# A change to a kernel

A Trainium2 kernel in raw Bass. Each change is traced through the code before it is run; then its result is given, and at the end why.

## The inputs

From the reference program:

~~~python
D_MODEL = 2048
BATCH = 1
SEQ = 256
DEPTH = 1
NSA_HEADS = 16
NSA_KV_GROUPS = 4
NSA_HEAD_DIM = 128
CMP_BLOCK = 32
CMP_STRIDE = 16
SEL_BLOCK = 64
SEL_TOPK = 16
WINDOW = 512
Q_BLOCK = 128
ROPE_THETA = 10000.0
FORCED_SCORE = 1.0e4
SSM_EXPAND = 2
SSM_D_INNER = SSM_EXPAND * D_MODEL
SSM_HEAD_DIM = 64
SSM_HEADS = SSM_D_INNER // SSM_HEAD_DIM
SSM_GROUPS = 8
SSM_STATE = 128
CONV_WIDTH = 4
SSD_CHUNK = 128
XBC_W = SSM_D_INNER + 2 * SSM_GROUPS * SSM_STATE
D_FF = 4 * D_MODEL
EPS = 1e-6
NEG_INF = -1e30
TINY = 1e-30
Q_W = NSA_HEADS * NSA_HEAD_DIM
KV_W = NSA_KV_GROUPS * NSA_HEAD_DIM
NSA_GATE_W = 3 * NSA_HEADS
IN_SIZES = (Q_W, KV_W, KV_W, KV_W, KV_W, KV_W, KV_W, NSA_GATE_W,
            SSM_D_INNER, XBC_W, SSM_HEADS, 2 * D_MODEL)
IN_W = sum(IN_SIZES)
kernel_name = "nsa_mamba2_gated_hybrid_block"
~~~

The reference program's inputs, by name, type and shape:

~~~text
x: float32 [1, 256, 2048]
positions: int32 [1, 256]
norm_mix_w: float32 [1, 2048]
w_in: float32 [1, 2048, 19568]
cmp_pos_k: float32 [1, 32, 128]
cmp_pos_v: float32 [1, 32, 128]
cmp_k_w1: float32 [1, 4096, 128]
cmp_k_w2: float32 [1, 128, 128]
cmp_v_w1: float32 [1, 4096, 128]
cmp_v_w2: float32 [1, 128, 128]
conv_w: float32 [1, 4, 6144]
conv_b: float32 [1, 6144]
dt_bias: float32 [1, 64]
a_log: float32 [1, 64]
ssm_d: float32 [1, 64]
ssm_norm_w: float32 [1, 4096]
w_proj_nsa: float32 [1, 2048, 2048]
w_proj_ssm: float32 [1, 4096, 2048]
w_out: float32 [1, 2048, 2048]
norm_mlp_w: float32 [1, 2048]
w_up: float32 [1, 2048, 8192]
w_down: float32 [1, 8192, 2048]
norm_final_w: float32 [2048]
~~~

## The kernel

This version passes the check below. Parts that the changes do not touch are left out, as marked.

~~~python
from contextlib import ExitStack
import numpy as np
import concourse.bass as bass
from concourse import mybir
F32 = mybir.dt.float32
F32R = mybir.dt.float32r
BF16 = mybir.dt.bfloat16
I32 = mybir.dt.int32
ALU = mybir.AluOpType
ACT = mybir.ActivationFunctionType
AX = mybir.AxisListType
ds = bass.ds
P = 128
S = 256
# ... lines 15 to 17 left out
NG = 4
# ... lines 19 to 26 left out
SH = 64
DI = 4096
XBCW = DI + 2 * SG * P
NC = 512
KT = 16
# ... lines 32 to 40 left out
CN1, CSN, CN2, CCB, CCW, CPK, CPV = 0, 16, 48, 64, 112, 304, 336
C_SMALL, C_KC, C_VC, C_KS, C_VS, C_KW, C_VW, C_AT = 0, 1, 2, 3, 4, 5, 6, 7
# ... lines 43 to 45 left out
C_PB1 = C_L1 + 8
# ... lines 47 to 51 left out
E_U, E_KC, E_VC, E_KS, E_KW, E_AT = 0, 4, 5, 6, 7, 8
# ... lines 53 to 68 left out
def build(nc, a, out):
    ctx = ExitStack()
    with ctx:
        def sb(name, shape, dt=F32, c=ctx):
            return c.enter_context(nc.sbuf_tensor(name, shape, dt))
        def sem(name):
            return ctx.enter_context(nc.semaphore(name))
        acc = [[ctx.enter_context(nc.psum_tensor(f"acc{i}{t}", [P, NC], F32)) for t in range(2)] for i in range(2)]
        TR = [ctx.enter_context(nc.psum_tensor(f"tr{b}", [P, NC], F32)) for b in range(2)]
        X6 = ctx.enter_context(nc.psum_tensor("x6", [P, NC], F32))
        X7 = ctx.enter_context(nc.psum_tensor("x7", [P, NC], F32))
# ... lines 80 to 82 left out
        LAh = sb("LAh", [P, KT, S], F32R)
        LAl = sb("LAl", [P, KT, S], F32R)
        LBh = sb("LBh", [P, KT, S], F32R)
        LBl = sb("LBl", [P, KT, S], F32R)
        GA = sb("GA", [P, 2, D])
        GB = sb("GB", [P, 2, D])
        BCT = sb("BCT", [P, KT, S])
        H = BCT[:, :, :].rearrange("p a b -> p (a b)").rearrange("p (t n) -> p t n", t=2)
        XR = sb("XR", [P, 2, NC])
        Y = sb("Y", [P, 2, NC])
# ... lines 93 to 99 stand in the diff
        DST = sb("DST", [P, SH])
        EA1 = sb("EA1", [P, SH])
        DBC = sb("DBC", [P, SH])
        CWs = sb("CWs", [P, 5, 4])
        SS = sb("SS", [P, 16])
        SS2 = sb("SS2", [P, 2, 4])
        VV = sb("VV", [P, 4])
        RSX = sb("RSX", [P, 4])
# ... lines 108 to 113 stand in the diff
        s_mm = sem("group_multiplied")
        s_acc = sem("chunk_evacuated")
        s_xa = sem("act_half_evacuated")
# ... lines 117 to 128 left out
        s_ss = sem("squares_summed")
# ... lines 130 to 136 left out
        s_dts = sem("dt_steps_dve")
        s_dta = sem("dt_steps_act")
        s_acs = sem("cumulative_sums")
# ... lines 140 to 154 left out
        s_xs = sem("conv_output_ready")
        s_pg = sem("scan_operands_staged")
        s_xd = sem("scan_inputs_ready")
# ... lines 158 to 165 stand in the diff
        s_stc = sem("state_copied")
        s_y0 = sem("first_chunk_product")
        s_y0d = sem("first_chunk_read")
        s_ey = sem("second_chunk_products")
# ... lines 170 to 172 left out
        s_e3 = sem("y_transposed")
        s_e3a = sem("y_read_by_act")
        s_e3d = sem("y_read_by_dve")
# ... lines 176 to 183 left out
        def load_chunk(sp, C, w, k0, c0, n=NC, extra=None):
# ... lines 185 to 191 left out
        def split_hi(act, C, j):
# ... lines 193 to 200 left out
            act.activation(hi[:, sl, :, 0:n], raw[:, sl, :, 0:n], ACT.Copy).then_inc(s_hi, 1)
        def split_lo(dve, C, j):
# ... lines 203 to 205 left out
            dve.tensor_tensor(lo[:, sl, :, 0:n], raw[:, sl, :, 0:n], hi[:, sl, :, 0:n].bitcast(F32),
                              ALU.subtract).then_inc(s_lo, 1)
        def slots(eng, split, C, n, hooks, last=False):
            for s in range(n):
                g = s + LEAD
                if not (last and g >= n):
                    split(eng, C + g // 8, g % 8)
                for h in hooks.get(s, ()):
                    h()
        def mm_chunk(pe, C, par, Lh, Ll, hooks, s0=0, need=None, n=NC):
            if not (isinstance(C, int) and C < 2):
                pe.wait_ge(s_acc, C - 1)
            for j in range(8):
                for (se, v) in (need or {}).get(j, ()):
                    pe.wait_ge(se, v)
                mm_group(pe, 8 * C + j, par, j, Lh, Ll, n)
                for h in hooks.get(s0 + j, ()):
                    h()
# ... lines 224 to 242 left out
        def pe_turn(pe, e, src, ready=(), banks=None, sm=None):
            if banks is None:
                pe_event(pe, e, ready)
            else:
                for (se, v) in ready:
                    pe.wait_ge(se, v)
            for b in range(2):
                for ct in (2 * b, 2 * b + 1):
                    for t in range(2):
                        x = pe.transpose((banks or TR)[b][:, (ct % 2) * S + t * P:(ct % 2) * S + (t + 1) * P],
                                         src[:, t, ct * P:(ct + 1) * P], identf[:, :])
                x.then_inc(sm or s_tr, 1)
        def act_split_t(act, e, Lh, k0, wc=None, banks=None, sm=None, done=None):
            for b in range(2):
                act.wait_ge(sm or s_tr, 2 * e + b + 1)
                for c in range(2):
                    ct = 2 * b + c
                    o = Lh[:, k0 + ct, :] if isinstance(k0, int) else Lh[:, ds(k0 + ct, 1), :]
                    src = (banks or TR)[b][:, c * S:(c + 1) * S]
                    if not isinstance(k0, int):
                        src = src.unsqueeze(1)
                    x = act.activation(o, src, ACT.Copy, scale=wc[:, ct:ct + 1] if wc is not None else 1.0)
                x.then_inc(done or s_tra, 1)
        def dve_split_t(dve, e, Lh, Ll, k0, wc=None, banks=None, sa=None, done=None):
            for b in range(2):
                dve.wait_ge(sa or s_tra, 2 * e + b + 1)
                for c in range(2):
                    ct = 2 * b + c
                    dyn = not isinstance(k0, int)
                    o = Ll[:, ds(k0 + ct, 1), :] if dyn else Ll[:, k0 + ct, :]
                    h = Lh[:, ds(k0 + ct, 1), :] if dyn else Lh[:, k0 + ct, :]
                    src = (banks or TR)[b][:, c * S:(c + 1) * S]
                    if dyn:
                        src = src.unsqueeze(1)
                    if wc is None:
                        x = dve.tensor_tensor(o, src, h.bitcast(F32), ALU.subtract)
                    else:
                        x = dve.scalar_tensor_tensor(o, src, wc[:, ct:ct + 1], h.bitcast(F32), ALU.mult, ALU.subtract)
            x.then_inc(done or s_trd, 1)
        XCT = sb("XCT", [P, 8, S])
        XC = XCT[:, 0:4, :]
# ... lines 284 to 296 left out
        KV = view(NG * S, "p (g s) -> p g s", g=NG)
# ... lines 298 to 300 left out
        W2 = view(2 * HD, "p (n d) -> p n d", n=2)
        ROWS = view(3 * SH, "p (n h) -> p n h", n=3)
        SM = view(2 * SMALL, "p (t n) -> p t n", t=2)
# ... lines 304 to 309 stand in the diff
            return GB[:, t, D - NC + b * S:D - NC + (b + r1 - r0) * S]
        def V_(t, b):
            return V3[:, 2 * t + b, :] if t + b < 2 else GA[:, 1, D - NC:D]
        VCB = GA[0:NCMP, 0, D - NC:D].rearrange("p (g d) -> p g d", g=NG)
        flat_y = Y[:, :, :].rearrange("p t n -> p (t n)")
# ... lines 315 to 336 left out
        def key_cols(b, g):
            return KG[:, g:g + 2, :, b * P:(b + 1) * P]
        post = ExitStack()
# ... lines 340 to 352 stand in the diff
        CBB = flat_th[:, 0:3 * P].rearrange("p (n l) -> p n l", n=3)
# ... lines 354 to 359 stand in the diff
            last = {12: 11, 13: 11}
            return {last.get(s, s): h for s, h in hooks.items()}
        def heads4(x):
            return x.rearrange("p (h d) -> p h d", h=4)
# ... lines 364 to 367 left out
        SMT = Y[0:SMALL, 1, 0:S]
# ... lines 369 to 420 left out
        def _(pool):
            def rms(n, width, o):
                pool.wait_ge(s_ss, n)
# ... lines 424 to 448 left out
            small = [
# ... lines 450 to 459 left out
                (DBC[:, :], a["ssm_d"].partition_broadcast(P)),
# ... lines 461 to 469 left out
            for n, w in enumerate(("cmp_k_w1", "cmp_v_w1")):
                for q in range(4):
                    pool.wait_ge(s_lo, 8 * n + 2 * q + 6)
                    i0, i1 = CMP // 4 * q, CMP // 4 * (q + 1)
                    pool.dma_start(w1v[n][:, :, :].rearrange("p t n -> p (t n)").rearrange("p (i h) -> p i h", i=CMP)[:, i0:i1, :],
# ... lines 475 to 480 stand in the diff
                pool.tensor_copy(CWs[:, 0:4, :], taps[:, :, ds(tile, 4)]).then_inc(s_cw, 1)
                pool.tensor_copy(CWs[:, 4, :], COLS[:, ds(tile + CCB, 4)]).then_inc(s_cw, 1)
            pool.wait_ge(s_kcr, 2)
            pool.wait_ge(s_vcd, 1)
            pool.wait_ge(s_acc, C_AT)
            with pool.Fori(0, NG) as i:
# ... lines 487 to 490 left out
                for kt in range(2):
                    for b in range(2):
                        pool.tensor_copy(VSs[:, kt, b, :], V_(kt, b)[:, ds(HD * i, HD)]).then_inc(s_stage, 1)
                pool.tensor_copy(VCs[0:NCMP, :].unsqueeze(1), VCB[:, ds(i, 1), :]).then_inc(s_stage, 1)
# ... lines 495 to 513 stand in the diff
                    pool.tensor_tensor(heads8(XD[:, t, :]), heads8(XTOK[:, t, :]),
                                       DBC[:, ds(8 * g, 8)].unsqueeze(2).broadcast_to([P, 8, SH]),
# ... lines 516 to 542 stand in the diff
            pool.dma_start(GA[:, 0, :], a["norm_final_w"].partition_broadcast(P)).then_inc(s_wf, 16)
            for n, o in ((1, RS[:, 2:4]), (2, RS[:, 0:2])):
                pool.wait_ge(s_v, n)
                pool.tensor_tensor(o, VV[:, 0:2], mhalf[:, 0:2], ALU.pow).then_inc(s_pow, 1)
        @block.tensor
        def _(pe):
            pe.wait_ge(s_const, 1)
            pe.wait_ge(s_nw, 16)
            pe.transpose(X6[:, 0:16], NAT[0:16, 4, :], identf[0:16, 0:16]).then_inc(s_colp, 1)
            for n in range(4):
                free = [(s_tra, 2 * n - 2), (s_trd, n - 1)] if n > 1 else []
                pe_turn(pe, E_U + n, GA[:, :, NC * n:NC * (n + 1)], [(s_x[n], 16)] + free, banks=UB[n % 2], sm=s_tr)
# ... lines 555 to 577 left out
            def cumsum():
                pe.wait_ge(s_dts, 2)
                da = DA[:, :, :].rearrange("p t h -> p (t h)")
                pe.wait_ge(s_colc, 2)
                pe.matmul(X6[:, 0:P], tri[:, :], da, start=True, stop=True)
                pe.matmul(X6[:, P:2 * P], ones[:, :], da, start=True, stop=True).then_inc(s_acs, 1)
# ... lines 584 to 591 left out
            def compress_k2():
                pe.wait_ge(s_hs, 1)
                pe.wait_ge(s_w2, 32)
                pe.wait_ge(s_dts, 3)
                pe.matmul(X6[0:NG * NCMP, 0:HD], HS[:, :], W2[:, 0, :], start=True, stop=True).then_inc(s_hid, 1)
            def compress_k3():
                pe.wait_ge(s_kcr, 1)
                n = NG * NCMP
                pe.transpose(X6[:, P:P + n], KCN[:, 0, :], identf[0:n, 0:n]).then_inc(s_hid, 1)
            def compress_v2():
                pe.wait_ge(s_hs, 2)
                pe.wait_ge(s_kcr, 2)
                for g in range(NG):
                    x = pe.matmul(X6[0:NCMP, HD * g:HD * (g + 1)], HS[:, NCMP * g:NCMP * (g + 1)], W2[:, 1, :],
# ... lines 606 to 612 stand in the diff
                                             4: [compress_k3], 6: [lambda: compress(1)]})
            mm_chunk(pe, C_VS, 0, LAh, LAl, {0: [compress_v2],
                                             2: [lambda: pe_turn(pe, E_KS, Y, [(s_rope, 1)])]})
            mm_chunk(pe, C_KW, 1, LAh, LAl, {})
            mm_chunk(pe, C_VW, 0, LAh, LAl, {2: [lambda: pe_turn(pe, E_KW, Y, [(s_rope, 2)])]})
            def scores(i, r, e):
# ... lines 619 to 624 left out
                for b in range(2):
                    pe.matmul(X6[:, b * S + P:b * S + S], identb[:, :], maskq[:, :], start=(b == 0), stop=False,
# ... lines 627 to 637 left out
            def turn_probs(i, r, e):
                pe_event(pe, e, [(s_p, 4 * i + r + 1)])
                for b in range(2):
# ... lines 641 to 643 left out
                    pe.transpose(TR[b][:, 384:512], PC[:, b, :], identf[:, :]).then_inc(s_tr, 1)
# ... lines 645 to 654 left out
            for i in range(0, NG):
                C, e = C_AT + 4 * i, E_AT + PER_AT * i
                hooks = {SL_Q: [lambda: pe_turn(pe, e + EQ, Y, [(s_rope, i + 3)])],
                         SL_BC: [lambda: pe_turn(pe, e + EBC, XR, [(s_acc, C + 2)])]}
# ... lines 659 to 664 left out
                for k in range(4):
                    mm_chunk(pe, C + k, (C_AT + k) % 2, LAh, LAl,
                             {s - 8 * k: v for s, v in hooks.items() if s // 8 == k})
            for i in range(0, 2):
# ... lines 669 to 711 stand in the diff
                    for ct in range(4):
                        x = pe.transpose(TR[t][:, ct * P:(ct + 1) * P], XC[:, ct, t * P:(t + 1) * P], identf[:, :])
                    x.then_inc(s_tr, 1)
            def scan_iteration(C, par, e, m, g=None):
                hooks = scan_hooks(g) if g is not None else {}
                hooks[8] = hooks.get(8, []) + [lambda: pe_turn(pe, e, XR, [(s_acc, C + 1)])]
                hooks[15] = [lambda: turn_back(e + 1, m)]
                for k in range(2):
                    mm_chunk(pe, C + k, (par + k) % 2, LAh, LAl, {s - 8 * k: v for s, v in hooks.items() if s // 8 == k})
# ... lines 721 to 723 left out
            for i in range(0, 2):
                for k in range(2):
                    mm_chunk(pe, C_PB1 + 2 * i + k, (C_PB1 + k) % 2, LBh, LBl, {}, need={0: [(s_e3d, 5)]})
# ... lines 727 to 730 left out
            pe.wait_ge(s_acc, C_PB2 - 1)
            for s, (c, j) in enumerate(PAIR):
                if s == 6:
                    pe.wait_ge(s_acc, C_PB2)
                if s == 12:
                    pe.wait_ge(s_e3d, 9)
# ... lines 737 to 756 left out
        def _(act):
# ... lines 758 to 760 left out
            def copy_t(e, o):
                act.wait_ge(s_tr, 2 * e + 1)
                act.activation(o, TR[0][:, :].rearrange("p (a s) -> p a s", a=2) if len(o.shape) == 3 else
                               TR[0][:, :].rearrange("p (a k n) -> p a k n", a=2, k=2), ACT.Copy).then_inc(s_tra, 2)
# ... lines 765 to 771 left out
            def squares_of_x(t):
                for n in range(4):
                    act.wait_ge(s_x[n], 16)
                act.activation(XCT[:, :, :].rearrange("p a s -> p (a s)"), GA[:, t, :], ACT.Square,
                               accum_out=SS[:, t:t + 1])
                act.drain().then_inc(s_ss, 1)
# ... lines 778 to 782 left out
            def copy_small():
                act.wait_ge(s_mm, 8)
                act.activation(SMT[:, :], acc[0][0][0:SMALL, 0:S], ACT.Copy).then_inc(s_smt, 1)
            def gates_dt():
                act.wait_ge(s_rx, 1)
                act.wait_ge(s_smt, 2)
                act.activation(SM[:, 0, :], acc[0][1][:, 0:SMALL], ACT.Copy, scale=RSX[:, 0:1]).then_inc(s_xa, 1)
                act.wait_ge(s_acc, 1)
                act.activation(SM[:, :, 0:3 * NH], SM[:, :, 0:3 * NH], ACT.Tanh, scale=0.5).then_inc(s_dta, 1)
                act.wait_ge(s_small, 16 * N_SMALL)
                act.activation(ROWS[:, 1, :], ROWS[:, 1, :], ACT.Exp).then_inc(s_dta, 1)
            def softplus():
                act.wait_ge(s_dts, 1)
# ... lines 796 to 804 stand in the diff
            def hidden(n, cnt):
                act.wait_ge(s_hid, cnt)
# ... lines 807 to 813 stand in the diff
            slots(act, split_hi, C_VS, 8, {2: [lambda: copy_t(E_KS, key_cols(0, 0))],
                                           7: [lambda: take(C_VS, 0, V_(0, 0))]})
            slots(act, split_hi, C_KW, 8, {7: [lambda: take(C_KW, 1, XR[:, 0, :])]})
            slots(act, split_hi, C_VW, 8, {2: [lambda: copy_t(E_KW, key_cols(1, 0))],
                                           7: [lambda: take(C_VW, 0, V_(0, 1))]})
            def exps(n):
                act.wait_ge(s_nm, n + 1)
                for k in range(4):
                    b = k % 2
                    o = PB[:, S * b:S * (b + 1)] if k < 2 else PB[:, 512 + P * b:512 + P * (b + 1)]
                    src = X6[:, S * b:S * (b + 1)] if k < 2 else X7[:, P * b:P * (b + 1)]
                    act.activation(o, src, ACT.Exp, scale=SCALE, bias=NM[:, k:k + 1], accum_out=SUM[:, k:k + 1])
                act.activation(EC[:, :, :], SCB[:, :, :], ACT.Exp).then_inc(s_ex, 1)
            def copy_probs(e):
                act.wait_ge(s_tr, 2 * e + 1)
                act.activation(PTS[:, 0, :], TR[0][:, :], ACT.Copy).then_inc(s_tra, 2)
            def head_out(h, e):
                act.wait_ge(s_tr, 2 * e + 2)
                act.activation(LBh[:, ds(h, 1), :], TR[0][:, 0:S].unsqueeze(1), ACT.Copy).then_inc(s_tra, 2)
# ... lines 833 to 845 left out
            def conv_tanh(m):
                act.wait_ge(s_cvp, m + 2)
                act.activation(TH[:, :, :], XC[:, :, :], ACT.Tanh).then_inc(s_ct, 1)
            def gate_first(C, par, G, c0):
                take(C, par, G[:, 0, ds(c0, NC)], func=ACT.Tanh, scale=RSX[:, 2:3])
            def gate_second(C, G, c0):
                act.wait_ge(s_acc, C + 1)
                act.activation(G[:, 1, ds(c0, NC)], G[:, 1, ds(c0, NC)], ACT.Tanh, scale=0.5).then_inc(s_gt, 1)
            act.drain().then_inc(s_ex, 1)
            with act.Fori(0, NG) as i:
# ... lines 856 to 871 left out
                slots(act, split_hi, C, 32, hk)
            with act.Fori(0, 2) as i:
                slots(act, split_hi, C_PA + 2 * i, 16, {})
            def take_z(C, par, t):
                take(C, par, ZR[:, 0, :])
                act.wait_ge(s_acc, C + 1)
                act.activation(ZT[:, :, :], ZR[:, :, :], ACT.Tanh, scale=0.5).then_inc(s_zt, 1)
            def token_rows(e):
# ... lines 880 to 905 stand in the diff
                hk[8] = [lambda: conv(e, m)]
                hk[12] = hk.get(12, []) + [lambda: conv_tanh(m)]
                hk[15] = [lambda: take_z(C + 1, (par + 1) % 2, m), lambda: token_rows(e + 1)]
                slots(act, split_hi, C, 16, hk)
# ... lines 910 to 912 left out
            with act.Fori(0, 2) as i:
                slots(act, split_hi, C_PB1 + 2 * i, 16, {})
# ... lines 915 to 917 left out
            hk[15] = [lambda: act_split_t(act, E_PB2, LAh, 0)]
            slots(act, split_hi, C_PB2, 16, hk)
            for n in range(2, 4):
                slots(act, split_hi, C_PB2 + n, 8, {2: [lambda: act_split_t(act, E_PB2 + n - 1, LAh, 4 * n - 4)]})
            def residual_squares(C, n):
                act.wait_ge(s_acc, C + 1)
                for t in range(2):
                    act.activation(XC[:, 2 * t:2 * t + 2, :].rearrange("p a s -> p (a s)"), H[:, t, NC * n:NC * (n + 1)],
                                   ACT.Square, accum_out=SS2[:, t, n:n + 1]).then_inc(s_ss, 1)
# ... lines 927 to 947 left out
            for n in range(2):
                cols = slice(D // 2 * n, D // 2 * (n + 1))
                act.activation(GB[:, 0, cols], GB[:, 0, cols], ACT.Copy, scale=RS[:, 0:1]).then_inc(s_fin[0], 1)
        @block.vector
        def _(dve):
            def take(C, par, o, xa, n=NC):
                dve.wait_ge(s_xa, xa)
                dve.tensor_scalar(o, acc[par][1][:, 0:n], RSX[:, 1:2], None, ALU.mult).then_inc(s_acc, 1)
            def copy_t(e, o):
                dve.wait_ge(s_tr, 2 * e + 2)
                dve.tensor_copy(o, TR[1][:, :].rearrange("p (a s) -> p a s", a=2) if len(o.shape) == 3 else
                                TR[1][:, :].rearrange("p (a k n) -> p a k n", a=2, k=2)).then_inc(s_trd, 1)
            def rope():
# ... lines 961 to 969 left out
                dve.tensor_tensor(Y[:, :, :], Y[:, :, :], T2, ALU.add).then_inc(s_rope, 1)
# ... lines 971 to 1012 left out
            def gates_dt():
                dve.wait_ge(s_rx, 1)
                dve.wait_ge(s_xa, 1)
                dve.tensor_scalar(SM[:, 1, :], acc[0][1][:, SMALL:2 * SMALL], RSX[:, 1:2], None, ALU.mult).then_inc(s_acc, 1)
# ... lines 1017 to 1022 left out
                dve.tensor_tensor(TM[:, 1, :, :], TM[:, 0, :, :], TM[:, 1, :, :], ALU.max).then_inc(s_dts, 1)
            def softplus():
                dve.wait_ge(s_dta, 1)
# ... lines 1026 to 1029 left out
                dve.wait_ge(s_dta, 4)
# ... lines 1031 to 1038 left out
                dve.tensor_tensor(ln, ln, m, ALU.add)
# ... lines 1040 to 1046 left out
                dve.scalar_tensor_tensor(DT[:, :, :], x0, 0.0, ln, ALU.max, ALU.add)
                dve.drain()
                dve.scalar_tensor_tensor(DA[:, :, :], DT[:, :, :], -1.0, ROWS[:, 1, :].unsqueeze(1).broadcast_to([P, 2, SH]),
                                         ALU.mult, ALU.mult).then_inc(s_dts, 1)
            def cumsums():
                dve.wait_ge(s_acs, 1)
# ... lines 1053 to 1061 stand in the diff
                dve.drain()
                q = KV[:, :, :].rearrange("p g (j i) -> p g j i", i=STR)
                for h in range(2):
                    x = dve.tensor_tensor(XP[:, STR * h:STR * (h + 1), :, :].rearrange("p i g j -> p g j i"), q[:, :, h:h + NCMP, :],
                                          COLS[:, c + STR * h:c + STR * (h + 1)].unsqueeze(1).unsqueeze(1).broadcast_to([P, NG, NCMP, STR]),
                                          ALU.add)
                dve.drain().then_inc(s_xp, 1)
            def hidden(n):
                dve.wait_ge(s_hta, n + 1)
                dve.scalar_tensor_tensor(HS[:, :], HT[:, :], 1.0, X7[:, 0:NG * NCMP], ALU.add, ALU.mult).then_inc(s_hs, 1)
            def key_rope():
                n = NG * NCMP
                dve.wait_ge(s_hid, 2)
                dve.tensor_scalar(KCN[:, 0, :], X6[0:n, 0:HD], 0.5, None, ALU.mult)
# ... lines 1076 to 1081 left out
                dve.tensor_tensor(KCN[:, 0, :], KCN[:, 0, :], KCN[:, 1, :], ALU.add).then_inc(s_kcr, 1)
            def key_copy():
                dve.wait_ge(s_hid, 3)
                dve.tensor_copy(KG[:, :, 0, 2 * P:2 * P + NCMP], X6[:, P:P + NG * NCMP].rearrange("p (g j) -> p g j", g=NG)).then_inc(s_kcr, 1)
            def value_copy():
                dve.wait_ge(s_hid, 5)
                dve.tensor_scalar(VCB[:, :, :].rearrange("p g d -> p (g d)"), X6[0:NCMP, :], 0.5, None, ALU.mult).then_inc(s_vcd, 1)
            def take_rope(C, par, xa):
                take(C, par, XR[:, 1, :], xa)
                dve.drain()
                rope()
# ... lines 1093 to 1101 stand in the diff
                                           7: [lambda: take(C_VS, 0, V_(1, 0), C_VS + 1)]})
            slots(dve, split_lo, C_KW, 8, {7: [lambda: take_rope(C_KW, 1, C_KW + 1)]})
            slots(dve, split_lo, C_VW, 8, {2: [lambda: copy_t(E_KW, key_cols(1, 2))],
                                           7: [lambda: take(C_VW, 0, V_(1, 1), C_VW + 1)]})
            def maxima(n):
                dve.wait_ge(s_sc, n + 1)
                dve.tensor_reduce(MX[:, 0:2], X6[:, :].rearrange("p (b k) -> p b k", b=2), AX.X, ALU.max)
                dve.tensor_reduce(MX[:, 2:4], X7[:, 0:S].rearrange("p (b k) -> p b k", b=2), AX.X, ALU.max)
                dve.tensor_tensor(SCB[:, :, :], X7[:, S:S + 2 * NCMP].rearrange("p (t j) -> p t j", t=2), CNEG[:, :, :], ALU.add)
# ... lines 1111 to 1115 left out
                dve.scalar_tensor_tensor(SCB[:, :, :], SCB[:, :, :], SCALE, NM[:, 4:6].unsqueeze(2).broadcast_to([P, 2, NCMP]),
                                         ALU.mult, ALU.add).then_inc(s_nm, 1)
# ... lines 1118 to 1138 left out
            def head_out(h, e):
                dve.wait_ge(s_tra, 2 * e + 2)
                dve.tensor_tensor(LBl[:, ds(h, 1), :], TR[0][:, 0:S].unsqueeze(1), LBh[:, ds(h, 1), :].bitcast(F32),
                                  ALU.subtract).then_inc(s_trd, 1)
# ... lines 1143 to 1150 left out
            def conv_out(m, o):
                dve.wait_ge(s_ct, m + 1)
                dve.scalar_tensor_tensor(o, TH[:, :, :], 1.0, XC[:, :, :], ALU.add, ALU.mult).then_inc(s_xs, 1)
# ... lines 1154 to 1158 left out
            dve.drain().then_inc(s_e3d, 1)
            with dve.Fori(0, NG) as i:
# ... lines 1161 to 1176 left out
                hk.setdefault(SL_BC + 8, []).append(lambda: conv_out(i, BCT[:, ds(4 * i, 4), :]))
                hk.setdefault(27, []).append(lambda: gate_out(GA, NC * i, 2 * i))
                slots(dve, split_lo, C, 32, hk)
            def mult_gate(C, par, cols):
                dve.wait_ge(s_mm, 8 * C + 8)
                for t in range(2):
                    x = dve.tensor_tensor(GA[:, t, cols], acc[par][t][:, :], GA[:, t, cols], ALU.mult)
                x.then_inc(s_acc, 1)
            with dve.Fori(0, 2) as i:
# ... lines 1186 to 1195 stand in the diff
                                  tri[:, :].unsqueeze(1).broadcast_to([P, 2, P]), ALU.mult)
                dve.tensor_copy(CBB[:, 2, :], X7[:, 2 * P:3 * P]).then_inc(s_cbc, 1)
                dve.wait_ge(s_zt, g + 1)
                dve.scalar_tensor_tensor(ZT[:, :, :], ZT[:, :, :], 1.0, ZR[:, :, :], ALU.add, ALU.mult)
                dve.drain()
            def scan_y0(g):
                dve.wait_ge(s_y0, g + 1)
                dve.wait_ge(s_xdd, 2 * g + 2)
                dve.tensor_tensor(Y[:, 0, :], X7[:, :], XD[:, 0, :], ALU.add).then_inc(s_y0d, 1)
            def scan_y1(g):
                dve.wait_ge(s_ey, g + 1)
                YO = XDT[:, 0, :]
                dve.tensor_tensor(heads8(YO), heads8(X6[:, :]),
                                  EA1[:, ds(8 * g, 8)].unsqueeze(2).broadcast_to([P, 8, SH]), ALU.mult)
                dve.tensor_tensor(Y[:, 1, :], X7[:, :], XD[:, 1, :], ALU.add)
                dve.drain()
                dve.tensor_tensor(Y[:, 1, :], Y[:, 1, :], YO, ALU.add)
# ... lines 1213 to 1222 stand in the diff
                    x = dve.tensor_tensor(heads8(XDT[:, c, :]), heads8(XTOK[:, c, :]),
                                          DT[:, c, ds(8 * t, 8)].unsqueeze(2).broadcast_to([P, 8, SH]), ALU.mult)
                x.then_inc(s_trd, 1)
                dve.drain()
                dve.tensor_tensor(heads8(XDS[:, :]), heads8(XDT[:, 0, :]),
                                  DST[:, ds(8 * t, 8)].unsqueeze(2).broadcast_to([P, 8, SH]), ALU.mult).then_inc(s_xd, 1)
            def scan_iteration(C, par, e, m, xa, t, g=None, k0=None):
                hk = scan_hooks(g, k0) if g is not None else {}
                hk[7] = hk.get(7, []) + [lambda: take(C, par, XR[:, 1, :], xa + 1)]
# ... lines 1232 to 1234 left out
                hk[12] = [lambda: conv_out(m, XC[:, :, :])]
                hk[15] = [lambda: take(C + 1, (par + 1) % 2, ZR[:, 1, :], xa + 2), lambda: scan_inputs(t, e + 1)]
                slots(dve, split_lo, C, 16, hk)
            def add_gated(groups, par, cols, o, T):
                dve.wait_ge(s_mm, groups)
                for t in range(2):
                    x = dve.tensor_tensor(T[:, t, :], acc[par][t][:, :], GB[:, t, cols], ALU.mult)
                x.then_inc(s_acc, 1)
                dve.drain()
                return dve.tensor_tensor(GA[:, :, cols] if o is None else o[:, :, :], GA[:, :, cols], T[:, 0:2, :], ALU.add)
            scan_iteration(C_X0, C_X0 % 2, E_X0, 4, XA_X0, 0)
            with dve.Fori(0, 4) as i:
# ... lines 1247 to 1254 stand in the diff
                add_gated(groups, (C_PB2 + n) % 2, slice(NC * n, NC * n + NC), MG[n % 2], MG[n % 2]).then_inc(s_mg, 1)
            hk = last_hooks(scan_hooks(7, 12))
            hk[13] = hk.get(13, []) + [lambda: merge(0, 8 * C_PB2 + 14)]
            hk[15] = [lambda: dve_split_t(dve, E_PB2, LAh, LAl, 0), lambda: merge(1, 8 * C_PB2 + 16)]
            slots(dve, split_lo, C_PB2, 16, hk)
            for n in range(2, 4):
                slots(dve, split_lo, C_PB2 + n, 8, {2: [lambda: dve_split_t(dve, E_PB2 + n - 1, LAh, LAl, 4 * n - 4)],
                                                    7: [lambda: merge(n, 8 * (C_PB2 + n) + 8)]})
            def add_residual(C, par, n):
                dve.wait_ge(s_mm, 8 * C + 8)
                for t in range(2):
                    x = dve.tensor_tensor(H[:, t, NC * n:NC * (n + 1)], acc[par][t][:, :], H[:, t, NC * n:NC * (n + 1)], ALU.add)
                x.then_inc(s_acc, 1)
# ... lines 1268 to 1275 left out
            def row_variance(n):
                dve.wait_ge(s_ss, n)
                dve.tensor_reduce(SS[:, 0:2], SS2[:, :, :], AX.X, ALU.add)
                dve.drain()
                dve.tensor_scalar(VV[:, 0:2], SS[:, 0:2], 1.0 / D, EPS, ALU.mult, ALU.add).then_inc(s_v, 1)
            row_variance(SS_WO)
            dve.wait_ge(s_pow, 10)
            def mlp_rows(C, par, xa):
                dve.wait_ge(s_xa, xa)
                dve.tensor_scalar(XR[:, 1, :], acc[par][1][:, :], RS[:, 3:4], 0.0, ALU.mult, ALU.max).then_inc(s_acc, 1)
                dve.drain()
                dve.tensor_tensor(Y[:, :, :], XR[:, :, :], XR[:, :, :], ALU.mult).then_inc(s_ff, 1)
# ... lines 1288 to 1333 left out
~~~

## The check

Each version is built for the chip and then run in the instruction-level simulator with its race detector on. The run must end, and the outputs must be finite and agree with the reference within bounds. A version can fail by a data race, a semaphore race, a deadlock, NaN or inf, wrong values, a read of memory that it has not written, or a refusal by the build. The simulator fills memory that was never written with NaN and refuses most reads of bytes that still belong to an earlier tile.

## Change 1, to the kernel above

~~~diff
--- before.py
+++ after.py
@@ -93,7 +93,6 @@
         COLS = sb("COLS", [P, 368])
         identf = sb("identf", [P, P])
         tri = sb("tri", [P, P])
-        DAh = sb("DAh", [P, 2, SH], F32R)
         DT = sb("DT", [P, 2, SH])
         DA = sb("DA", [P, 2, SH])
         ACS = sb("ACS", [P, 2, SH])
@@ -108,6 +107,7 @@
         RS = sb("RS", [P, 4])
         mhalf = sb("mhalf", [P, 4])
         inv = sb("inv", [P, 4])
+        acs_rows = nc.dram_tensor("acs_rows", (SH * S,), F32).ap()
         s_raw = [sem(f"raw{i}") for i in range(RING)]
         s_hi = sem("hi_done")
         s_lo = sem("lo_done")
@@ -158,8 +158,11 @@
         s_xdd = sem("skip_term_ready")
         s_cb = sem("cb_products")
         s_cbc = sem("cb_copied")
-        s_dk = sem("decay_sums")
-        s_pl = sem("steps_spread")
+        s_att = sem("cumulative_sums_transposed")
+        s_atc = sem("cumulative_rows_copied")
+        s_ato = sem("cumulative_rows_stored")
+        s_row = sem("cumulative_rows_spread")
+        s_na = sem("negative_sums_staged")
         s_dx = sem("decay_ready")
         s_w = sem("scan_weights_ready")
         s_st = sem("state_product")
@@ -304,6 +307,7 @@
         TM = view(10 * SH, "p (n t h) -> p n t h", n=5, t=2)
         ANG = view(3 * SH, "p (n h) -> p n h", n=3)
         KK = view(3 * SH, "p (n h) -> p n h", n=3)
+        ACST = Y[0:SH, 1, S:2 * S]
         RR = Y[:, 0, 0:6 * SH].rearrange("p (f n h) -> p f n h", f=2, n=3)
         def QT(r0, r1):
             t, b = r0 // 2, r0 % 2
@@ -340,13 +344,9 @@
         XTOK = sb("XTOK", [P, 2, NC], c=post)
         XDT = sb("XDT", [P, 2, NC], c=post)
         XDS = Y[:, 1, :]
-        BTg = Y[:, 0, 0:S]
-        CTg = sb("CTg", [P, S], c=post)
-        SU = sb("SU", [P, P], F32R, c=post)
-        MH = sb("MH", [P, NC], F32R, c=post)
-        ML = sb("ML", [P, NC], F32R, c=post)
         NWs = sb("NWs", [P, 4], c=post)
-        W = sb("W", [P, 4, NC], c=post)
+        NAs = sb("NAs", [P, 2, 8], c=post)
+        W = sb("W", [P, 8, 2, P], c=post)
         ZT = sb("ZT", [P, 2, NC], c=post)
         post.close()
         flat_th = TH.rearrange("p a s -> p (a s)")
@@ -354,6 +354,7 @@
         ST = flat_th[:, NC:2 * NC]
         XD = XTOK
         MG = (Y, XR)
+        PT = XC.rearrange("p a s -> p (a s)").rearrange("p (t n) -> p t n", t=2)
         ZR = XR
         block = ctx.enter_context(nc.Block())
         def last_hooks(hooks):
@@ -475,6 +476,8 @@
                                    a[w].rearrange("(i d) h -> d i h", d=P)[:, i0:i1, :]).then_inc(s_w1[n], 16)
             for n, w in enumerate(("cmp_k_w2", "cmp_v_w2")):
                 pool.dma_start(W2[:, n, :], a[w]).then_inc(s_w2, 16)
+            pool.wait_ge(s_atc, 1)
+            pool.dma_start(acs_rows.rearrange("(h l) -> h l", h=SH), ACST).then_inc(s_ato, 16)
             def stage_conv(m, tile):
                 pool.wait_ge(s_cvp, m + 1)
                 taps = COLS[:, CCW:CCW + 192].rearrange("p (i t) -> p i t", i=4)
@@ -495,19 +498,13 @@
                 stage_conv(i, 32 + 4 * i)
             def stage_scan(g):
                 pool.wait_ge(s_e3d, g + 1)
-                pool.tensor_copy(BTg[:, :].unsqueeze(1), BCT[:, ds(g, 1), :]).then_inc(s_pg, 1)
-                pool.tensor_copy(CTg[:, :].unsqueeze(1), BCT[:, ds(g + 8, 1), :]).then_inc(s_pg, 1)
                 pool.tensor_copy(NWs[:, :], COLS[:, ds(4 * g + CSN, 4)]).then_inc(s_pg, 1)
-            def spread(g, b):
-                c, hb = b // 2, b % 2
-                if b:
-                    pool.wait_ge(s_dk, 4 * g + b)
-                for o, da in ((MH, DAh), (ML, DA)):
-                    v = da[:, c, ds(8 * g + 4 * hb, 4)]
-                    if da is DAh:
-                        v = v.bitcast(F32)
-                    pool.tensor_tensor(heads4(o[:, :]), tri[:, :].unsqueeze(1).broadcast_to([P, 4, P]),
-                                       v.unsqueeze(2).broadcast_to([P, 4, P]), ALU.mult).then_inc(s_pl, 1)
+            def load_rows(g):
+                if not (isinstance(g, int) and g == 0):
+                    pool.wait_ge(s_ey, g)
+                pool.tensor_copy(NAs[:, :, :], ACS[:, :, ds(8 * g, 8)]).then_inc(s_na, 1)
+                pool.dma_start(W[:, :, :, :].rearrange("p h c l -> p (h c l)"),
+                               acs_rows[ds(8 * S * g, 8 * S)].partition_broadcast(P)).then_inc(s_row, 16)
             def skip_term(g, e):
                 pool.wait_ge(s_trd, e + 1)
                 for t in range(2):
@@ -516,27 +513,23 @@
                                        ALU.mult).then_inc(s_xdd, 1)
             pool.wait_ge(s_trd, E_X0)
             pool.wait_ge(s_tra, 2 * E_X0)
-            pool.tensor_scalar(SU[:, :], tri[:, :], -1.0, 1.0, ALU.mult, ALU.add)
+            pool.wait_ge(s_ato, 16)
+            pool.tensor_scalar(ACS[:, :, :], ACS[:, :, :], -1.0, None, ALU.mult)
             pool.drain()
             def scan_iteration(t, m, e):
-                if not (isinstance(t, int) and t == 0):
-                    for b in (1, 2, 3):
-                        spread(t - 1, b)
                 stage_conv(m, 4 * t)
+                load_rows(t)
                 if not (isinstance(t, int) and t == 0):
                     rms(2 + 2 * t, NC, RS[:, 0:2])
                 stage_scan(t)
-                spread(t, 0)
                 skip_term(t, e + 1)
             scan_iteration(0, 4, E_X0)
             with pool.Fori(0, 4) as i:
                 scan_iteration(1 + i, 5 + i, E_L1 + 2 * i)
             with pool.Fori(0, 3) as i:
                 scan_iteration(5 + i, 9 + i, E_L2 + 2 * i)
-            for b in (1, 2, 3):
-                spread(7, b)
             rms(18, NC, RS[:, 0:2])
-            pool.wait_ge(s_pg, 24)
+            pool.wait_ge(s_ey, 8)
             for t in range(2):
                 pool.dma_start(H[:, t, :], x_rows[:, t, :]).then_inc(s_hr, 16)
             pool.wait_ge(s_mg, 4)
@@ -606,7 +599,12 @@
                                   start=True, stop=True)
                 x.then_inc(s_hid, 1)
             mm_chunk(pe, C_KC, 1, LAh, LAl, {0: [turn_small], 1: [turn_columns], 6: [cumsum]})
-            mm_chunk(pe, C_VC, 0, LAh, LAl, {2: [lambda: pe_turn(pe, E_KC, XR, [(s_acc, C_KC + 1)])],
+            def turn_cumsums():
+                pe.wait_ge(s_dts, 3)
+                for t in range(2):
+                    x = pe.transpose(X6[0:SH, S + t * P:S + (t + 1) * P], ACS[:, t, :], identf[:, :])
+                x.then_inc(s_att, 1)
+            mm_chunk(pe, C_VC, 0, LAh, LAl, {0: [turn_cumsums], 2: [lambda: pe_turn(pe, E_KC, XR, [(s_acc, C_KC + 1)])],
                                              6: [lambda: compress(0)]})
             mm_chunk(pe, C_KS, 1, LAh, LAl, {0: [compress_k2],
                                              2: [lambda: pe_turn(pe, E_VC, XR, [(s_acc, C_VC + 1)])],
@@ -669,43 +667,36 @@
                 for k in range(2):
                     mm_chunk(pe, C_PA + 2 * i + k, (C_PA + k) % 2, LBh, LBl, {}, need={7: [(s_trd, E_X0)]})
             def scan_cb(g):
-                pe.wait_ge(s_pg, 3 * g + 3)
                 pe.wait_ge(s_e3d, g + 1)
+                BTg, CTg = BCT[:, g, :], BCT[:, g + 8, :]
                 pe.transpose(X7[:, 2 * P:3 * P], BTg[:, 0:P], identf[:, :])
                 for c in range(2):
                     x = pe.matmul(X7[:, c * P:(c + 1) * P], BTg[:, c * P:(c + 1) * P], CTg[:, c * P:(c + 1) * P],
                                   start=True, stop=True)
                 x.then_inc(s_cb, 1)
-            def scan_decay(g, b):
-                pe.wait_ge(s_pl, 8 * g + 2 * b + 2)
-                if b:
-                    pe.wait_ge(s_dx, 4 * g + b)
-                pe.matmul(X6[:, :], SU[:, :], MH[:, :], start=True, stop=False)
-                pe.matmul(X6[:, :], SU[:, :], ML[:, :], start=False, stop=True).then_inc(s_dk, 1)
             def scan_state(g):
                 pe.wait_ge(s_cbc, g + 1)
                 pe.wait_ge(s_xd, g + 1)
                 pe.matmul(X7[:, :], CBB[:, 2, :], XDS[:, :], start=True, stop=True).then_inc(s_st, 1)
             def scan_y(c):
                 for h in range(8):
-                    x = pe.matmul(X7[:, h * SH:(h + 1) * SH], W[:, 2 * c + h // 4, (h % 4) * P:(h % 4 + 1) * P],
+                    x = pe.matmul(X7[:, h * SH:(h + 1) * SH], W[:, h, c, :],
                                   XDT[:, c, h * SH:(h + 1) * SH], start=True, stop=True)
                 return x
             def scan_y0(g):
                 pe.wait_ge(s_stc, g + 1)
-                pe.wait_ge(s_w, 4 * g + 2)
+                pe.wait_ge(s_w, 2 * g + 1)
                 scan_y(0).then_inc(s_y0, 1)
             def scan_y1(g):
                 pe.wait_ge(s_y0d, g + 1)
-                pe.wait_ge(s_w, 4 * g + 4)
-                pe.matmul(X6[:, :], CTg[:, P:S], ST[:, :], start=True, stop=True)
+                pe.wait_ge(s_w, 2 * g + 2)
+                pe.matmul(X6[:, :], BCT[:, g + 8, P:S], ST[:, :], start=True, stop=True)
                 scan_y(1).then_inc(s_ey, 1)
             def scan_turn_y(g):
                 pe_turn(pe, None, Y, [(s_yn, g + 1)], banks=(X6, X7), sm=s_e3)
             def scan_hooks(g):
-                return {0: [lambda: scan_cb(g), lambda: scan_decay(g, 0)], 2: [lambda: scan_decay(g, 1)],
-                        3: [lambda: scan_state(g)], 4: [lambda: scan_decay(g, 2)], 5: [lambda: scan_y0(g)],
-                        6: [lambda: scan_decay(g, 3)], 8: [lambda: scan_y1(g)], 12: [lambda: scan_turn_y(g)]}
+                return {0: [lambda: scan_cb(g)], 3: [lambda: scan_state(g)], 5: [lambda: scan_y0(g)],
+                        8: [lambda: scan_y1(g)], 12: [lambda: scan_turn_y(g)]}
             def turn_back(e, m):
                 pe_event(pe, e, [(s_xs, m + 2)])
                 for t in range(2):
@@ -796,9 +787,10 @@
                 act.activation(TM[:, 2, :, :], TM[:, 1, :, :], ACT.Exp, scale=-1.0).then_inc(s_dta, 1)
                 act.drain()
                 act.activation(TM[:, 3, :, :], TM[:, 2, :, :], ACT.Ln, bias=1.0).then_inc(s_dta, 1)
+            def copy_cumsums():
+                act.wait_ge(s_att, 1)
+                act.activation(ACST, X6[0:SH, S:2 * S], ACT.Copy).then_inc(s_atc, 1)
             def decay_ends():
-                act.wait_ge(s_acs, 1)
-                act.activation(DAh[:, :, :], DA[:, :, :], ACT.Copy).then_inc(s_dta, 1)
                 act.wait_ge(s_dts, 3)
                 act.activation(DST[:, :], DST[:, :], ACT.Exp).then_inc(s_dta, 1)
                 act.activation(EA1[:, :], ACS[:, 1, :], ACT.Exp).then_inc(s_dta, 1)
@@ -807,7 +799,7 @@
                 act.activation(HT[:, :], X7[:, 0:NG * NCMP], ACT.Tanh, scale=0.5).then_inc(s_hta, 1)
             slots(act, split_hi, C_SMALL, 8, {0: [lambda: squares_of_x(0)], 1: [lambda: squares_of_x(1)], 7: [copy_small]})
             slots(act, split_hi, C_KC, 8, {1: [gates_dt], 2: [softplus], 6: [sines], 7: [lambda: take(C_KC, 1, XR[:, 0, :])]})
-            slots(act, split_hi, C_VC, 8, {0: [decay_ends], 2: [lambda: copy_t(E_KC, KV[:, 0:2, :])], 6: [lambda: hidden(0, 1)],
+            slots(act, split_hi, C_VC, 8, {0: [decay_ends, copy_cumsums], 2: [lambda: copy_t(E_KC, KV[:, 0:2, :])], 6: [lambda: hidden(0, 1)],
                                            7: [lambda: take(C_VC, 0, XR[:, 0, :])]})
             slots(act, split_hi, C_KS, 8, {2: [lambda: copy_t(E_VC, KV[:, 0:2, :])], 6: [lambda: hidden(1, 4)],
                                            7: [lambda: take(C_KS, 1, XR[:, 0, :])]})
@@ -880,26 +872,31 @@
                 for t in range(2):
                     act.wait_ge(s_tr, 2 * e + t + 1)
                     act.activation(XTOK[:, t, :], TR[t][:, :], ACT.Copy).then_inc(s_tra, 1)
-            def scan_exp(g, b):
-                act.wait_ge(s_dk, 4 * g + b + 1)
-                act.activation(W[:, b, :], X6[:, :], ACT.Exp).then_inc(s_dx, 1)
+            def scan_exp(g, c):
+                act.wait_ge(s_na, g + 1)
+                act.wait_ge(s_row, 16 * g + 16)
+                for h in range(8):
+                    x = act.activation(W[:, h, c, :], W[:, h, c, :], ACT.Exp, bias=NAs[:, c, h:h + 1])
+                x.then_inc(s_dx, 1)
             def scan_state(g):
                 act.wait_ge(s_st, g + 1)
                 act.activation(ST[:, :], X7[:, :], ACT.Copy).then_inc(s_stc, 1)
             def scan_squares(g):
                 act.wait_ge(s_yg, g + 1)
                 for t in range(2):
-                    act.activation(W[:, t, :], Y[:, t, :], ACT.Square, accum_out=SS[:, t:t + 1]).then_inc(s_ss, 1)
+                    act.activation(ZT[:, t, :], Y[:, t, :], ACT.Square, accum_out=SS[:, t:t + 1]).then_inc(s_ss, 1)
             def scan_norm(g):
                 act.wait_ge(s_pow, g + 2)
                 for t in range(2):
                     x = act.activation(Y[:, t, :], Y[:, t, :], ACT.Copy, scale=RS[:, t:t + 1])
                 act.drain().then_inc(s_yn, 1)
+            def scan_split(g, k0):
+                act.wait_ge(s_pg, g + 1)
+                act_split_t(act, g, LBh, k0, NWs, banks=(X6, X7), sm=s_e3, done=s_e3a)
             def scan_hooks(g, k0):
-                return {0: [lambda: scan_exp(g, 0)], 2: [lambda: scan_exp(g, 1)], 3: [lambda: scan_state(g)],
-                        4: [lambda: scan_exp(g, 2)], 6: [lambda: scan_exp(g, 3)], 9: [lambda: scan_squares(g)],
-                        10: [lambda: scan_norm(g)],
-                        12: [lambda: act_split_t(act, g, LBh, k0, NWs, banks=(X6, X7), sm=s_e3, done=s_e3a)]}
+                return {0: [lambda: scan_exp(g, 0)], 1: [lambda: scan_exp(g, 1)],
+                        3: [lambda: scan_state(g)], 9: [lambda: scan_squares(g)],
+                        10: [lambda: scan_norm(g)], 12: [lambda: scan_split(g, k0)]}
             def scan_iteration(C, par, e, m, g=None, k0=None):
                 hk = scan_hooks(g, k0) if g is not None else {}
                 hk[7] = [lambda: take(C, par, XR[:, 0, :])]
@@ -1053,9 +1050,6 @@
                 dve.tensor_copy(ACS[:, :, :].rearrange("p t h -> p (t h)"), X6[:, 0:P])
                 dve.drain()
                 dve.tensor_tensor(DST[:, :], X6[:, P:P + SH], ACS[:, 0, :], ALU.subtract).then_inc(s_dts, 1)
-            def low_steps():
-                dve.wait_ge(s_dta, 5)
-                dve.tensor_tensor(DA[:, :, :], DA[:, :, :], DAh[:, :, :].bitcast(F32), ALU.subtract)
             def blocks(n, e, c):
                 copy_t(e, KV[:, 2:4, :])
                 dve.wait_ge(s_tra, 2 * e + 2)
@@ -1093,9 +1087,10 @@
             slots(dve, split_lo, C_SMALL, 8, {})
             slots(dve, split_lo, C_KC, 8, {1: [gates_dt], 2: [columns, angles], 3: [softplus],
                                            4: [lambda: reduce_angles(0)], 5: [lambda: reduce_angles(1)], 6: [cumsums], 7: [lambda: take(C_KC, 1, XR[:, 1, :], C_KC + 1)]})
-            slots(dve, split_lo, C_VC, 8, {1: [low_steps], 2: [lambda: blocks(0, E_KC, CPK)], 6: [lambda: hidden(0)],
+            slots(dve, split_lo, C_VC, 8, {2: [lambda: blocks(0, E_KC, CPK)], 6: [lambda: hidden(0)],
                                            7: [lambda: take(C_VC, 0, XR[:, 1, :], C_VC + 1)]})
             dve.wait_ge(s_sin, 4)
+            dve.wait_ge(s_ato, 16)
             slots(dve, split_lo, C_KS, 8, {1: [key_rope], 2: [lambda: blocks(1, E_VC, CPV)], 5: [key_copy],
                                            6: [lambda: hidden(1)], 7: [lambda: take_rope(C_KS, 1, C_KS + 1)]})
             slots(dve, split_lo, C_VS, 8, {1: [value_copy], 2: [lambda: copy_t(E_KS, key_cols(0, 2))],
@@ -1186,10 +1181,15 @@
                 C = C_PA + 2 * i
                 slots(dve, split_lo, C, 16, {7: [lambda: mult_gate(C, C_PA % 2, ds(2 * NC * i, NC))],
                                              15: [lambda: mult_gate(C + 1, (C_PA + 1) % 2, ds(2 * NC * i + NC, NC))]})
-            def scan_w(g, b):
-                dve.wait_ge(s_dx, 4 * g + b + 1)
-                dve.tensor_tensor(heads4(W[:, b, :]), heads4(W[:, b, :]),
-                                  CBB[:, b // 2, :].unsqueeze(1).broadcast_to([P, 4, P]), ALU.mult).then_inc(s_w, 1)
+            def scan_w(g, c):
+                dve.wait_ge(s_dx, 2 * g + c + 1)
+                for hb in range(2):
+                    v = W[:, 4 * hb:4 * hb + 4, c, :]
+                    x = dve.scalar_tensor_tensor(v, v, 1.0, CBB[:, c, :].unsqueeze(1).broadcast_to([P, 4, P]), ALU.min, ALU.mult)
+                x.then_inc(s_w, 1)
+            def scan_split(g, k0):
+                dve.wait_ge(s_pg, g + 1)
+                dve_split_t(dve, g, LBh, LBl, k0, NWs, banks=(X6, X7), sa=s_e3a, done=s_e3d)
             def scan_first(g):
                 dve.wait_ge(s_cb, g + 1)
                 dve.tensor_tensor(CBB[:, 0:2, :], X7[:, 0:2 * P].rearrange("p (c l) -> p c l", c=2),
@@ -1213,10 +1213,8 @@
                 dve.drain()
                 dve.scalar_tensor_tensor(Y[:, :, :], Y[:, :, :], 0.5, ZT[:, :, :], ALU.mult, ALU.mult).then_inc(s_yg, 1)
             def scan_hooks(g, k0):
-                return {0: [lambda: scan_first(g)], 1: [lambda: scan_w(g, 0)],
-                        3: [lambda: scan_w(g, 1)], 5: [lambda: scan_w(g, 2), lambda: scan_y0(g)],
-                        7: [lambda: scan_w(g, 3)], 8: [lambda: scan_y1(g)],
-                        13: [lambda: dve_split_t(dve, g, LBh, LBl, k0, NWs, banks=(X6, X7), sa=s_e3a, done=s_e3d)]}
+                return {0: [lambda: scan_first(g)], 1: [lambda: scan_w(g, 0)], 3: [lambda: scan_w(g, 1)], 5: [lambda: scan_y0(g)], 8: [lambda: scan_y1(g)],
+                        13: [lambda: scan_split(g, k0)]}
             def scan_inputs(t, e):
                 dve.wait_ge(s_tra, 2 * e + 2)
                 for c in range(2):
@@ -1247,8 +1245,8 @@
                 scan_iteration(C_L1 + 2 * i, C_L1 % 2, E_L1 + 2 * i, 5 + i, XA_X0 + 2 + 2 * i, i + 1, i, 4 * i)
             with dve.Fori(0, 2) as i:
                 C = C_PB1 + 2 * i
-                slots(dve, split_lo, C, 16, {7: [lambda: add_gated(8 * C + 8, C_PB1 % 2, ds(2 * NC * i, NC), None, W[:, 2:4, :])],
-                                             15: [lambda: add_gated(8 * C + 16, (C_PB1 + 1) % 2, ds(2 * NC * i + NC, NC), None, W[:, 2:4, :])]})
+                slots(dve, split_lo, C, 16, {7: [lambda: add_gated(8 * C + 8, C_PB1 % 2, ds(2 * NC * i, NC), None, PT)],
+                                             15: [lambda: add_gated(8 * C + 16, (C_PB1 + 1) % 2, ds(2 * NC * i + NC, NC), None, PT)]})
             with dve.Fori(0, 3) as i:
                 scan_iteration(C_L2 + 2 * i, C_L2 % 2, E_L2 + 2 * i, 9 + i, XA_X0 + 10 + 2 * i, i + 5, i + 4, 4 * i)
             def merge(n, groups):
~~~

### Trace

1. Hunks in order.
- `DAh` goes; DRAM tensor `acs_rows` of 64·256 floats arrives.
- Semaphores `s_dk`, `s_pl` become `s_att`, `s_atc`, `s_ato`, `s_row`, `s_na`.
- `ACST` names `Y[0:64, 1, 256:512]`.
- `CTg`, `SU`, `MH`, `ML`, `BTg` go; `NAs` is added; `W` becomes [P,8,2,P]; `PT` is a view of `XC`.
- Pool: store of `ACST`, negation of `ACS`, `load_rows` instead of `spread`, shorter `stage_scan`; the H load waits on `s_ey`.
- PE: `turn_cumsums` into X6; `scan_cb` and `scan_y1` read `BCT`; the decay matmuls go.
- ACT: `copy_cumsums`, new `scan_exp`, squares into `ZT`, `scan_split`.
- DVE: `low_steps` goes, `s_ato` wait, new `scan_w`, `scan_split`, gated adds through `PT`.

2. Space. The old post tensors from `CTg` to `ZT` took 256+128+512+512+4+2048+1024 = 4484 floats per partition; the new ones take 4+16+2048+1024 = 3092. `W` keeps 2048 floats. Three semaphores are added net. Space does not grow.

3. Transposed cumulative sums: is ACS complete, and X6 free? `turn_cumsums` waits `s_dts` at 3. The increments are gates (1), `DA` (2) and `DST` (3); `DST` follows the copy into `ACS` and a drain, and it is also the last DVE read of X6. The output is `X6[0:64, 256+128t : ...]`, two [64,128] fp32 transposes of [128,64], legal within one bank. Nothing in that bank is being accumulated.

4. Who next writes X6, and has ACT finished reading it? `compress_k2` writes X6 in C_KS slot 0 after `s_hs` 1. That comes from DVE `hidden(0)`, after `s_hta` 1 from ACT `hidden(0,1)` in C_VC slot 6, queued behind `copy_cumsums` in slot 0. ACT is strict FIFO in the Trainium skill, so the bank conflict is closed by `dve.wait_ge(s_hta, n + 1)`.

5. Renumbered `s_dta`: gates add 2 and softplus 2; the removed copy was the fifth. The printed wait for 5 was in `low_steps`, also removed; the wait for 4 stands. `DA` is now read only by the fp32 cumulative sum among printed lines.

6. Bytes of `ACST`. `SMT` occupies `Y[..,1,0:256]` and `RR` occupies `Y[:,0,0:384]`, so these two aliases are disjoint from `ACST`. Some `flat_y` views sit in left-out lines 315 to 336 and are not judged. The first printed rewrite of Y is rope in C_KS slot 7, behind `dve.wait_ge(s_ato, 16)`.

7. Can that wait lock? Pool reaches the store after its last `s_lo` wait, 8+6+6 = 20. DVE has issued at least 24 low splits by the end of C_VC, before the new wait. `s_atc` needs ACT C_VC slot 0, which needs PE group 16; that group's splits are already issued. No cycle appears.

8. Negation in place: readers of old `ACS` are the PE transposes, `DST`, and `EA1`. `EA1` is ahead of `copy_cumsums` on ACT, so `pool.wait_ge(s_ato, 16)` follows all of them. The Pool copy to `NAs` comes after a drain and uses the same partitions, so the Q7 core hazard does not arise.

9. Layout. `acs_rows[h*256 + c*128 + l]` matches the rows of `ACST`. For g=3 the slice starts at 6144, and 2048 floats give `W[p,h,c,l]` = ACS of head 24+h, chunk c, token l. With bias −ACS at token p, Exp gives exp(a_l − a_s). PE uses `W[:, h, c, :]` as lhsT with s on partitions, which is right. Low-triangle masking lives in CBB, multiplied by `tri`.

10. Could the exponential overflow for l < s? There a_l − a_s is positive, perhaps large. `ALU.min` with 1.0 precedes `ALU.mult`, so an infinity becomes 1 before it meets the mask's 0; no NaN. For l ≥ s the exponent is not positive, so the clamp does no harm. Whether the exponent passes fp32's range depends on inputs not printed; an infinity would be confined to W.

11. `load_rows` over trips. t=0: no wait on `s_ey`; the aliased region is guarded by `s_trd` E_X0 and `s_tra` 2·E_X0, issued before it. t=1: waits `s_ey` 1, set by PE slot 8 for g=0; ACT waits `s_row` 16 and `s_na` 1 for g=0, already requested in t=0. t=7: waits 7, then ACT waits 128 for g=7. PE's read of W for g−1 ends with `s_ey`, and ACT's use of NAs preceded that through `s_dx`, `s_w`. Only one row DMA is in flight, so partial counts from another DMA cannot satisfy `s_row`.

12. Pool order in trip t: `stage_conv`, `load_rows`, rms, `stage_scan`, `skip_term`. Does anything ahead of PE slot 8 need work behind the `s_ey` wait? `scan_y1(t-1)` needs `s_w` 2t, `s_y0d`, and `skip_term(t-1)`, all from the previous Pool trip. ACT conv in slot 8 needs `stage_conv`, which comes first. Squares arrive in slot 9, then rms. No deadlock.

13. New semaphore counts: `s_dx` and `s_w` rise twice per g; PE waits 2g+1 and 2g+2, 15 and 16 at g=7. The increments sit on the last instruction of in-order queues. `s_pg` now rises once; both splits wait g+1, and `stage_scan(g+1)` waits `s_e3d` g+2, after both split reads of NWs.

14. BCT read directly: PE loops in the printed code are Python ranges, so `BCT[:, g, :]` is expected to have an integer index; line 721 to 723 is unseen. The removed `s_pg` wait is replaced for data by `turn_back`'s `s_xs` wait, which comes after all four BCT writes. H overwrites BCT only after `s_ey` 8, the last read. X6 in `scan_y1` follows `s_e3d` g+1, after the previous splits.

15. ZT as square scratch: `s_yg` follows its last DVE read, and `take_z` rewrites it in slot 15 before `s_zt`. No live value is lost.

16. PT across PB1: W already holds rows for g=4 there, so moving scratch off W is required. The last L1 PE read of XC is passed to DVE by `s_tr`, `s_tra` in `scan_inputs`. The next ACT conv write in slot 8 comes after ACT's slot 3 wait `s_st`, which needs `s_cbc` from DVE `scan_first` behind the adds and a drain. XC's size, 4·256, equals [2,512].

17. Forecast: no fault follows from printed lines. The riskiest new access is the row DMA into W, closed by `pool.wait_ge(s_ey, g)` and `act.wait_ge(s_row, 16 * g + 16)`. Residual risk lies in unseen views of Y and an intermediate infinity.

Verdict before the run: it passes the check (chance of passing: 78 in 100).

### Result

The version produced NaN or inf.

~~~text
NonfiniteError: dt.float32@W_set:[[2048, 128], [1, 128]]_acted has 206 nonfinite elements, 1.25732421875%
~~~

## Trying a fix

The message reports 206 of 128 x 128 results nonfinite (1.257%) in an activation on `W`: partition step 2048, free count 128, the shape of `W[:, h, c, :]` in the new `scan_exp`. It computes exp(a_l - a_s) from falling sums. Where l < s the exponent is positive, and past about 88.7 fp32 Exp gives infinity. Step 10 raised this, but DVE's `ALU.min` comes only after ACT has written the infinity. The repair can bound the exponent at zero before Exp. ACT can do so without a new semaphore: Relu(a_s - a_l), drain, then Exp with scale -1.0. That needs the sums unnegated, so the Pool negation goes. The printed Exps for `DST` and `EA1` have non-positive exponents and need no change.

~~~diff
--- before.py
+++ after.py
@@ -515,5 +515,4 @@
             pool.wait_ge(s_tra, 2 * E_X0)
             pool.wait_ge(s_ato, 16)
-            pool.tensor_scalar(ACS[:, :, :], ACS[:, :, :], -1.0, None, ALU.mult)
             pool.drain()
             def scan_iteration(t, m, e):
@@ -877,6 +876,7 @@
                 act.wait_ge(s_row, 16 * g + 16)
                 for h in range(8):
-                    x = act.activation(W[:, h, c, :], W[:, h, c, :], ACT.Exp, bias=NAs[:, c, h:h + 1])
-                x.then_inc(s_dx, 1)
+                    act.activation(W[:, h, c, :], W[:, h, c, :], ACT.Relu, scale=-1.0, bias=NAs[:, c, h:h + 1])
+                act.drain()
+                act.activation(W[:, :, c, :], W[:, :, c, :], ACT.Exp, scale=-1.0).then_inc(s_dx, 1)
             def scan_state(g):
                 act.wait_ge(s_st, g + 1)
~~~

Relu makes every input of Exp, after its scale, at most zero, so `W` stays within 0 and 1. Entries with l >= s keep their value; the others become 1 and meet the zeros of `CBB`. `s_dx` still rises once per chunk and no space is added. The drain orders Relu before Exp. Residual risks are the build's acceptance of Relu here and a fault in later, so far unreached scan work. Chance of passing: 84 in 100.

The patched version passed the check.

The run confirms that bounding the exponent before `Exp` removes the nonfinite values with the row DMA kept; it was not run on a chip. The patch cures the overflow and gives up the Pool negation. The forecast's "`W` stays within 0 and 1" is true only of the results of `Exp`: the sums and the Relu values in `W` may lie outside. The `ALU.min` in `scan_w` is no longer needed against overflow, as no exponent given to `Exp` is above 0.

## Why change 1 failed

The deciding rule, that a nonfinite result of an activation fails even if a later line would remove it, comes from the check's message: it names the result of an activation, not an output. Before the change no exponent given to the `Exp` that wrote `W` could be positive, because the masks in `SU` and `MH` left an empty sum for l < s.

On a chip (not run) the old min likely turns an infinity into 1 and the `tri` mask in `CBB` zeroes it, so only the checker objects.

The trace in hindsight. Step 10 went wrong. It asked the right question, found that a_l − a_s is "positive, perhaps large", and closed it with "an infinity would be confined to W". That assumed that only values reaching an output count; the check's list of failures names "NaN or inf" without limiting it to the outputs. `ALU.min` after `Exp` showed that values above 1 were expected there.

The removed lines were the evidence: `SU` is one minus `tri` and `MH` is `tri` times the steps, so each old sum took only tokens after s and up to l. Step 1 listed `SU` and `MH` as gone, and no step asked what their masks had guaranteed. The magnitudes of the input values are not printed, so before the run the overflow was a strong risk rather than a certainty.

Step 17 mentions "an intermediate infinity" yet ranks the row DMA as riskiest; the patched version keeps that DMA and its `s_ey` guard and passes. The space count in step 2 and the wait count of 20 in step 7 hold.

To carry over. When masked decay sums are replaced by differences of cumulative sums, check the sign and size of the exponent in the entries masked later, and place any clamp before `Exp`, since this check rejects an infinity in an activation's result even where a later line would remove it.
